# A change to a kernel

A Trainium2 kernel in raw Bass. Each change is traced through the code before it is run; then its result is given, and at the end why.

## The inputs

From the reference program:

~~~python
D_MODEL = 1024
BATCH = 1
SEQ = 2048
DEPTH = 2
CHUNK = 64
N_A_LAYERS = DEPTH // 2
N_B_LAYERS = DEPTH - N_A_LAYERS
RET_HEADS = 4
RET_QK_DIM = D_MODEL // RET_HEADS
RET_V_DIM = 2 * RET_QK_DIM
RET_WIDTH = RET_HEADS * RET_V_DIM
SWA_HEADS = 16
SWA_KV_HEADS = 2
SWA_GROUP = SWA_HEADS // SWA_KV_HEADS
SWA_HEAD_DIM = 64
SWA_WIDTH = SWA_HEADS * SWA_HEAD_DIM
WINDOW = 128
WINDOW_CHUNKS = WINDOW // CHUNK
ROPE_THETA = 10000.0
EPS = 1e-6
NEG_INF = -1e30
kernel_name = "yoco_retention_swa_sink_hybrid"
_drawn_inputs = setup_inputs
def setup_inputs(seed: int = 0) -> dict:
    key = jax.random.key(seed)
    ks = jax.random.split(key, 12)
    f32 = jnp.float32
    x = jax.random.normal(ks[0], (BATCH, SEQ, D_MODEL), f32)
    ret_norm = 1.0 + 0.02 * jax.random.normal(ks[1], (N_A_LAYERS, D_MODEL), f32)
    ret_w_in = jax.random.normal(ks[2], (N_A_LAYERS, D_MODEL, 2 * D_MODEL + 2 * RET_WIDTH), f32) * D_MODEL ** -0.5
    ret_w_out = jax.random.normal(ks[3], (N_A_LAYERS, RET_WIDTH, D_MODEL), f32) * RET_WIDTH ** -0.5
    kv_norm = 1.0 + 0.02 * jax.random.normal(ks[4], (D_MODEL,), f32)
    w_kv = jax.random.normal(ks[5], (D_MODEL, 2 * SWA_KV_HEADS * SWA_HEAD_DIM), f32) * D_MODEL ** -0.5
    swa_norm = 1.0 + 0.02 * jax.random.normal(ks[6], (N_B_LAYERS, D_MODEL), f32)
    swa_w_in = jax.random.normal(ks[7], (N_B_LAYERS, D_MODEL, 2 * SWA_WIDTH), f32) * D_MODEL ** -0.5
    swa_sinks = 2.0 + jax.random.normal(ks[8], (N_B_LAYERS, SWA_HEADS), f32)
    swa_w_out = jax.random.normal(ks[9], (N_B_LAYERS, SWA_WIDTH, D_MODEL), f32) * SWA_WIDTH ** -0.5
    final_norm = 1.0 + 0.02 * jax.random.normal(ks[10], (D_MODEL,), f32)
    return {"x": x, "ret_norm": ret_norm, "ret_w_in": ret_w_in, "ret_w_out": ret_w_out,
            "kv_norm": kv_norm, "w_kv": w_kv, "swa_norm": swa_norm, "swa_w_in": swa_w_in,
            "swa_sinks": swa_sinks, "swa_w_out": swa_w_out, "final_norm": final_norm}
def setup_inputs(seed=0):
    import zlib
    import numpy as np
    out = dict(_drawn_inputs(seed))
    spreads = {}
    factors = {'kv_norm': 8.0, 'swa_norm': 8.0, 'swa_sinks': 8.0, 'final_norm': 2.923}
    for name, (base, spread) in spreads.items():
        noise = np.random.default_rng([zlib.crc32(name.encode()), seed]).standard_normal(out[name].shape)
        drawn = base * np.exp(spread * noise) if base else spread * noise
        out[name] = __import__('jax').numpy.asarray(drawn.astype(out[name].dtype))
    for name, factor in factors.items():
        out[name] = (out[name] * factor).astype(out[name].dtype)
    return out
~~~

## The kernel

This version passes the check below. Parts that the changes do not touch are left out, as marked.

~~~python
from contextlib import ExitStack
import numpy as np
import concourse.bass as bass
from concourse import mybir
F32 = mybir.dt.float32
F32R = mybir.dt.float32r
I32 = mybir.dt.int32
ALU = mybir.AluOpType
ACT = mybir.ActivationFunctionType
AX_X = mybir.AxisListType.X
P = 128
SEQ, D = 2048, 1024
BT = 512
BLOCKS = SEQ // BT
TT = BT // P
KT = D // P
HEADS, DK, DV = 4, 256, 512
RC = 128
SH, SKV, SD = 16, 2, 64
# ... lines 20 to 24 left out
CHUNK = 2048
HEAD_CHUNKS = 8
POST_CHUNKS = 14
KV, Q0, Q1, O0 = 0, 1, 5, 10
GATE_CHUNK = [3, 3, 4, 4, 7, 7, 8, 9]
# ... lines 30 to 39 stand in the diff
        self.section, self.b, self.h = section, b, h
    def __call__(self, c, n):
        if self.section == "start":
            return n * c.unit
        base = c.credit + n
# ... lines 45 to 51 stand in the diff
def build(nc, x, x_t, stream, rope_a, rope_b, mask, ident, ret_cols, gains, sinks, fnorm, out):
    with ExitStack() as ctx:
        def sb(name, shape, dt=F32):
            return ctx.enter_context(nc.sbuf_tensor(name, shape, dt))
# ... lines 56 to 66 stand in the diff
        state = sb("state", [P, HEADS * 2 * DV])
        kwin = sb("kwin", [P, SKV, 10, CH])
# ... lines 69 to 85 left out
        xrstd = sb("xrstd", [P, 4])
# ... lines 87 to 102 left out
        fr = sb("fr", [P, 12288], F32R)
        qhl = [fr[:, i * 1024:(i + 1) * 1024].rearrange("p (d t) -> p d t", d=2) for i in range(2)]
        khl = [fr[:, 2048 + i * 1024:2048 + (i + 1) * 1024].rearrange("p (d t) -> p d t", d=2) for i in range(2)]
        shl = [fr[:, 2048 + i * 1024:2048 + i * 1024 + BT] for i in range(2)]
        kthl = [fr[:, 4096 + i * 1024:4096 + (i + 1) * 1024].rearrange("p (t d) -> p t d", t=TT) for i in range(2)]
# ... lines 108 to 113 stand in the diff
        rot = ff[:, 0:1024].rearrange("p (d t) -> p d t", d=2)
        sinp = ff[:, 1024:2048].rearrange("p (d t) -> p d t", d=2)
        on = ff[:, 0:2048].rearrange("p (t e) -> p t e", t=TT)
        sg = ff[:, 2048:4096].rearrange("p (t e) -> p t e", t=TT)
        krot = ff[:, 4096:5120].rearrange("p (d t) -> p d t", d=2)
# ... lines 119 to 124 stand in the diff
        qrot = ff[:, 9216:9728]
        qsin = ff[:, 9728:10240]
# ... lines 127 to 137 left out
        w_ready = [count(f"w_ready{i}", head=4, post=7, unit=16) for i in range(2)]
        w_stored = [count(f"w_stored{i}", head=4, post=7, unit=16) for i in range(2)]
        w_used = count("w_used", head=8, post=14, credit=2)
        ropes_loaded = count("ropes_loaded", post=2, unit=16, credit=2)
        x_loaded = count("x_loaded", post=1, unit=16, credit=1)
        out_stored = count("out_stored", post=4, unit=16, credit=1)
# ... lines 144 to 181 left out
        a_new = count("state_new", head=4, credit=1)
# ... lines 183 to 185 left out
        o_mm = count("o_tile", head=4, credit=1)
# ... lines 187 to 193 left out
        g_mm = count("g_tile", head=3)
        g_silu = count("g_silu", head=4)
        y_done = count("y_done", head=4)
        yt_mm = count("y_transposed", head=4)
# ... lines 198 to 204 stand in the diff
        k_tr = count("shared_k_transposed", post=1)
        k_carry = count("k_carried", post=1)
# ... lines 207 to 237 left out
        o2_mm = count("window_out_tile", post=6)
# ... lines 239 to 245 stand in the diff
        def chunk_view(c, kt):
            return [w[c % 2].rearrange("p (k n) -> p k n", k=kt) for w in (whi, wlo)]
        def chunk_gain(n):
# ... lines 249 to 251 left out
            if c == KV:
                return 1, 0, KT, CHUNK
# ... lines 254 to 259 stand in the diff
            def width(n):
                return CHUNK // 2 if n - HEADS * HEAD_CHUNKS in HALF_CHUNKS else CHUNK
            def raw_source(n):
                post = n - HEADS * HEAD_CHUNKS
                row = n - (post > HALF_CHUNKS[0])
                first = CHUNK // 2 if post == HALF_CHUNKS[1] else 0
# ... lines 266 to 270 left out
            for n in range(BLOCK_CHUNKS):
# ... lines 272 to 274 left out
                if n == 0:
                    for dst, src in ((idt[:, :], ident), (rcol[:, :], ret_cols), (tri[:, :], mask), (sink[:, :, :], sinks)):
                        sp.dma_start(dst, src).then_inc(consts.sem, 16)
# ... lines 278 to 280 left out
            for i in range(2):
                sp.wait_ge(w_stored[i].sem, 16 * (BLOCK_CHUNKS // 2))
# ... lines 283 to 297 stand in the diff
                pool.memset(junk[:, n:n + 1], 0.0).then_inc(c.sem, c.credit * c.unit)
            pool.memset(junk[:, len(credited):len(credited) + 1], 0.0).then_inc(inits.sem, 1)
# ... lines 300 to 304 left out
            def x_root(n):
                cols = slice(4, 16) if n else slice(0, 4)
# ... lines 307 to 311 left out
            def round_chunk(n):
                pool.wait_ge(w_loaded[n % 2].sem, 16 * (n // 2 + 1))
                pool.wait_ge(w_used.sem, n + 1)
# ... lines 315 to 321 stand in the diff
                    for k in range(kts):
                        ins = pool.tensor_scalar(hi[:, k, :], src[:, k, :], gain[:, norm, first_kt + k:first_kt + k + 1], 1.0, ALU.mult, ALU.mult)
                ins.then_inc(w_hi.sem, 1)
# ... lines 325 to 339 left out
            for c in range(POST_CHUNKS):
                round_chunk(HEADS * HEAD_CHUNKS + c)
# ... lines 342 to 354 stand in the diff
                pool.wait_ge(ms_done.sem, at(ms_done, 2 + t))
                pool.tensor_tensor(rstd[:, t:t + 1], ms[:, t:t + 1], mhalf[:, 0:1], ALU.pow).then_inc(rstd_done.sem, 1)
        @block.tensor
        def _(pe):
            def three(dst, lhs, rhs, start, stop):
                pe.matmul(dst, lhs[0], rhs[0], start=start, stop=False)
                pe.matmul(dst, lhs[0], rhs[1], start=False, stop=False)
                return pe.matmul(dst, lhs[1], rhs[0], start=False, stop=stop)
            def over_tokens(t, bank, c, width, xs, first_kt, kts, start, stop):
                w = chunk_view(c, kts)
                for k in range(kts):
                    tok = slice(t * P, (t + 1) * P)
                    mm = three(ps[:, bank, 0:width], [v[:, first_kt + k, tok] for v in xs],
                               [v[:, k, 0:width] for v in w], start and k == 0, stop and k == kts - 1)
                return mm
            xs = [xhi, xlo]
            def w_wait(at, c):
                pe.wait_ge(w_ready[c % 2].sem, at(w_ready[c % 2], c // 2 + 1))
            def next_rms_row(at, bank):
                pe.wait_ge(xdiag_done.sem, at(xdiag_done, 1))
                for t in range(TT):
                    mm = pe.matmul(ps[:, bank, t * P:(t + 1) * P], rdiag[:, t, :], idt[:, :], start=True, stop=True)
                mm.then_inc(xrow_mm.sem, 1)
# ... lines 378 to 389 stand in the diff
                                pe.wait_ge(x_lo.sem, at(x_lo, n + 1 - KT))
                            for f in range(2):
                                mm = three(ps[:, 2 * c + f, :], [v[:, k, f * P:(f + 1) * P] for v in w],
                                           [v[:, k, :] for v in xs], n == 0, n == KT - 1)
                        mm.then_inc(w_used.sem, 1)
# ... lines 395 to 399 left out
                    for t in range(TT):
                        if t % 2 == 0:
                            pe.wait_ge(rope_mul.sem, at(rope_mul, t + 2))
                        mm = over_tokens(t, t, 2, DV, xs, 0, 4, True, False)
# ... lines 404 to 469 left out
                    if last:
                        pe.wait_ge(a_new.sem, at(a_new, 4))
                        gate_first_half(0)
                    cross(3, False)
                    if not last:
                        pe.wait_ge(a_new.sem, at(a_new, 4))
# ... lines 476 to 507 stand in the diff
                    for t in range(TT):
                        tr = pe.transpose(ps[:, k, t * P:(t + 1) * P], hres[:, t, k * P:(k + 1) * P], idt[:, :])
                    tr.then_inc(ht_done.sem, 1)
                w_wait(at, KV)
                w = chunk_view(KV, KT)
                for k in range(KT):
                    if k in (0, 4, 5, 6, 7):
                        pe.wait_ge(x_lo.sem, at(x_lo, max(k + 1, 4)))
                    for t in range(TT):
                        mm = three(ps[:, t, 0:256], [v[:, k, t * P:(t + 1) * P] for v in xs],
# ... lines 518 to 520 left out
                def query_tile(i, half, t):
                    mm = over_tokens(t, (4 if i == 0 else 0) + t, Q0 + half, BT, xs, 4 * half, 4, half == 0, half == 1)
# ... lines 523 to 665 left out
        def _(act):
# ... lines 667 to 706 left out
                    act.wait_ge(fin.sem, Place("post", blk)(fin, t + 1))
                    act.dma_start(out[bass.ds(blk * BT + t * P, P), :], hres[:, t, :]).then_inc(out_stored.sem, 16)
            def one_block(b, first, last):
                def one_head(h, seam=False):
# ... lines 711 to 746 left out
                        act.wait_ge(out_stored.sem, Place("post", b - 1)(out_stored, 4))
# ... lines 748 to 753 left out
                    def yt_to_hi(t):
                        act.wait_ge(yt_mm.sem, at(yt_mm, t + 1))
                        act.activation(ythl[0][:, :, t * P:(t + 1) * P], ps[:, 4 + t, :].rearrange("p (e c) -> p e c", e=4),
                                       ACT.Copy).then_inc(yt_hi.sem, 1)
                    act.wait_ge(o_bias.sem, at(o_bias, 1))
# ... lines 759 to 773 stand in the diff
                else:
                    one_head(0, True)
# ... lines 776 to 802 left out
                def gate_silu(f):
                    act.wait_ge(g2_scaled.sem, at(g2_scaled, f + 1))
                    act.activation(sgt[:, f, :], sgt[:, f, :], ACT.Silu).then_inc(g2_silu.sem, 1)
# ... lines 806 to 858 left out
        def _(dve):
            def less_hi(dst, src, hi, c):
                return dve.tensor_tensor(dst, src, hi.bitcast(F32), ALU.subtract).then_inc(c.sem, 1)
# ... lines 862 to 875 left out
            def scale_ropes(at, bank):
                dve.wait_ge(ropes_loaded.sem, at(ropes_loaded, 2))
                dve.wait_ge(xrow_mm.sem, at(xrow_mm, 1))
                dve.tensor_tensor(cosa[:, :, :], cosa[:, :, :], ps[:, bank:bank + 1, :].broadcast_to([P, 2, BT]),
                                  ALU.mult).then_inc(ropes_scaled.sem, 1)
            def next_lo(at, first, n):
                k = X_ORDER[n]
                dve.wait_ge(x_hi.sem, at(x_hi, first + n + 1))
                scaled_less_hi(xlo[:, k, :], xt[:, k, :], gain[:, 0, k:k + 1], xhi[:, k, :], x_lo)
# ... lines 885 to 891 stand in the diff
                    for k in range(kts):
                        ins = dve.scalar_tensor_tensor(lo[:, k, :], src[:, k, :], gain[:, norm, first_kt + k:first_kt + k + 1],
                                                       hi[:, k, :].bitcast(F32), ALU.mult, ALU.subtract)
                ins.then_inc(w_ready[n % 2].sem, 16)
# ... lines 896 to 909 left out
            def norm_tile(blk, t, roots):
                dve.wait_ge(rstd_done.sem, Place("post", blk)(rstd_done, roots))
                dve.scalar_tensor_tensor(hres[:, t, :], hres[:, t, :], rstd[:, t:t + 1], fn[:, :],
                                         ALU.mult, ALU.mult).then_inc(fin.sem, 1)
            def final_norm(blk):
# ... lines 915 to 924 stand in the diff
                    st = state[:, bass.ds(h * (2 * DV), 2 * DV)]
                    decay_of = rcol[:, bass.ds(h * 16 + 12, 1)]
                    r_flat = [r.rearrange("p d e -> p (d e)") for r in rhl]
                    def rope(n, dst):
                        both = [P, 2, BT]
                        dve.tensor_tensor(rot, ps[:, 2 * n:2 * n + 2, :], cosa[:, 0:1, :].broadcast_to(both), ALU.mult).then_inc(rope_mul.sem, 1)
# ... lines 931 to 933 left out
                        dve.tensor_tensor(dst[:, 1, :], rot[:, 1, :], sinp[:, 0, :], ALU.add).then_inc(rope_rot.sem, 1)
                    dve.wait_ge(ropes_scaled.sem, at(ropes_scaled, 0))
                    dve.wait_ge(w_used.sem, at(w_used, 1))
                    rope(0, rot)
                    dve.wait_ge(rope_rot.sem, at(rope_rot, 2))
                    dve.wait_ge(q_hi.sem, at(q_hi, 1))
# ... lines 940 to 945 stand in the diff
                    dve.wait_ge(rope_rot.sem, at(rope_rot, 4))
# ... lines 947 to 950 left out
                    if first:
# ... lines 952 to 957 stand in the diff
                    dve.wait_ge(s_mm.sem, at(s_mm, 1))
                    dve.tensor_tensor(smask.rearrange("p (c q) -> p c q", c=TT), ps[:, 4, :].rearrange("p (c q) -> p c q", c=TT),
                                      tri[:, 0:RC].unsqueeze(1).broadcast_to([P, TT, RC]), ALU.mult).then_inc(s_masked.sem, 1)
                    dve.wait_ge(s_masked.sem, at(s_masked, 1))
                    dve.wait_ge(s_hi.sem, at(s_hi, 1))
# ... lines 963 to 968 stand in the diff
                    def state_update(c, times=1):
                        dve.wait_ge(u_mm.sem, at(u_mm, c + 1))
                        dve.wait_ge(r_lo.sem, at(r_lo, c + 1))
                        dve.scalar_tensor_tensor(st, st, decay_of, ps[:, 0:2, :].rearrange("p d e -> p (d e)"),
                                                 ALU.mult, ALU.add).then_inc(a_new.sem, times)
# ... lines 974 to 991 left out
                    if not last:
# ... lines 993 to 998 stand in the diff
                    dve.tensor_scalar(ov2[:, :], mv[:, :, 1], col(4), EPS, ALU.mult, ALU.add).then_inc(o_var.sem, 1)
                    dve.wait_ge(o_rstd.sem, at(o_rstd, 1))
                    dve.tensor_scalar(oscale[:, :], ors[:, :], col(8), None, ALU.mult).then_inc(o_scale.sem, 1)
                    dve.wait_ge(o_scale.sem, at(o_scale, 1))
# ... lines 1003 to 1009 stand in the diff
                        less_hi(ythl[1][:, :, t * P:(t + 1) * P], ps[:, 4 + t, :].rearrange("p (e c) -> p e c", e=4),
                                ythl[0][:, :, t * P:(t + 1) * P], yt_lo)
                    def add_to_h(n, t):
                        if t < 3:
                            dve.wait_ge(out_mm.sem, at(out_mm, 3 * n + t + 1))
# ... lines 1015 to 1045 stand in the diff
                else:
                    one_head(0, True)
                    with dve.Fori(1, HEADS) as h:
                        one_head(h)
                n0 = HEADS * HEAD_CHUNKS
# ... lines 1051 to 1219 left out
                else:
# ... lines 1221 to 1233 left out
                    mean_square_of(3)
# ... lines 1235 to 1242 stand in the diff
        inv = (1.0 / (np.float32(10000.0) ** (np.arange(0, dim, 2, dtype=np.float32) / np.float32(dim)))).astype(np.float32)
# ... lines 1244 to 1252 left out
    cols = np.zeros((P, HEADS, 16))
    for h in range(HEADS):
        g = 1.0 - 2.0 ** (-5.0 - h)
        for t in range(TT):
            row = (t % 2) * P + np.arange(P)
# ... lines 1258 to 1270 left out
        for base in (2 * D, 2 * D + HEADS * DV):
# ... lines 1272 to 1275 left out
    rows = inputs["swa_w_out"][0].reshape(SKV, SH // SKV, SD, D).transpose(1, 0, 2, 3).reshape(D, D)
# ... lines 1277 to 1283 left out
    stream = np.concatenate([c.reshape(P, CHUNK) for c in chunks], axis=0)
# ... lines 1285 to 1304 left out
~~~

## The check

Each version is built for the chip and then run in the instruction-level simulator with its race detector on. The run must end, and the outputs must be finite and agree with the reference within bounds. A version can fail by a data race, a semaphore race, a deadlock, NaN or inf, wrong values, a read of memory that it has not written, or a refusal by the build. The simulator fills memory that was never written with NaN and refuses most reads of bytes that still belong to an earlier tile.

## Change 1, to the kernel above

~~~diff
--- before.py
+++ after.py
@@ -30,10 +30,17 @@
 HALF_CHUNKS = (8, 9)
 STEP_CHUNK = {0: 6, 3: 7, 7: 8, 10: 9, 12: 10, 15: 11}
 BLOCK_CHUNKS = HEADS * HEAD_CHUNKS + POST_CHUNKS
+HALF = CHUNK // 2
+T1, T4, T3, T2 = 0, 1, 2, 3
+LATE_FIRST = (2, 3, 0, 1)
+A11, A12, A22, S1, S2, S3, S4 = range(7)
+HI_ORDER = (A22, S1, A11, A12, S3, S2, S4)
+LO_ORDER = (A22, A11, A12)
+SUM_ORDER = (S1, S3, S2, S4)
 class Count:
-    def __init__(self, sem, head=0, post=0, unit=1, credit=0):
+    def __init__(self, sem, head=0, post=0, unit=1, credit=0, since=0):
         self.sem, self.head, self.post = sem, head, post
-        self.unit, self.credit = unit, credit
+        self.unit, self.credit, self.since = unit, credit, since
         self.total = HEADS * head + post
 class Place:
     def __init__(self, section, b=0, h=None):
@@ -45,7 +52,7 @@
         if self.section == "post":
             base += HEADS * c.head
         assert base > 0
-        value = self.b * (c.total * c.unit) + base * c.unit
+        value = self.b * (c.total * c.unit) + (base - c.since * c.total) * c.unit
         if self.section == "head" and c.head:
             value = value + self.h * (c.head * c.unit)
         return value
@@ -56,11 +63,14 @@
         def count(name, **kw):
             return Count(ctx.enter_context(nc.semaphore(name)), **kw)
         ps = ctx.enter_context(nc.psum_tensor("ps", [P, 8, 512], F32))
-        raw = [sb(f"raw{i}", [P, CHUNK]) for i in range(2)]
+        with nc.sbuf_tensor("raw", [P, 2, CHUNK], F32) as raw_pair:
+            raw = [raw_pair[:, i, :] for i in range(2)]
+        sx = sb("sx", [P, 2, CHUNK], F32R)
         whl = [sb(f"whl{i}", [P, 2, CHUNK], F32R) for i in range(2)]
         whi = [w[:, 0, :] for w in whl]
         wlo = [w[:, 1, :] for w in whl]
         split_w = nc.dram_tensor("split_w", [BLOCK_CHUNKS * P, 2, CHUNK], F32, kind="Internal").ap()
+        comb_w = nc.dram_tensor("comb_w", [HEADS * 4 * P, 2, HALF], F32, kind="Internal").ap()
         hres = sb("hres", [P, TT, D])
         xhi = sb("xhi", [P, KT, BT], F32R)
         xlo = sb("xlo", [P, KT, BT], F32R)
@@ -108,6 +118,11 @@
         vhl = [fr[:, 6144 + i * 2048:6144 + (i + 1) * 2048].rearrange("p (t e) -> p t e", t=TT) for i in range(2)]
         ythl = [fr[:, 6144 + i * 2048:6144 + (i + 1) * 2048].rearrange("p (e t) -> p e t", e=4) for i in range(2)]
         rhl = [fr[:, 10240 + i * 1024:10240 + (i + 1) * 1024].rearrange("p (d e) -> p d e", d=2) for i in range(2)]
+        spots = (6144, 6656, 7168, 7680, 2048, 2560, 4096)
+        apart = (2048, 2048, 2048, 2048, 1024, 1024, 1024)
+        ahl = [[fr[:, at + i * gap:at + i * gap + 512].rearrange("p (t n) -> p t n", t=2) for i in range(2)]
+               for at, gap in zip(spots, apart)]
+        t4hl = fr[:, 10240:12288].rearrange("p (l n) -> p l n", l=2)
         y2hl = [fr[:, i * 4096:(i + 1) * 4096].rearrange("p (k t) -> p k t", k=KT) for i in range(2)]
         pthl = [fr[:, 8192 + i * 1024:8192 + (i + 1) * 1024].rearrange("p (a c) -> p a c", a=2) for i in range(2)]
         ff = sb("ff", [P, 10240])
@@ -119,6 +134,10 @@
         smask = ff[:, 5120:5120 + BT]
         qt = ff[:, 0:4096].rearrange("p (i n f c) -> p i n f c", i=2, n=NCH, f=4)
         sgt = ff[:, 4096:8192].rearrange("p (f t) -> p f t", f=KT)
+        asum = {S1: ff[:, 4096:4608], S2: ff[:, 4608:5120], S3: ff[:, 5120:5632], S4: ff[:, 5632:6144]}
+        asum = {k: v.rearrange("p (t n) -> p t n", t=2) for k, v in asum.items()}
+        usum = [sg[:, 2 * i:2 * i + 2, :] for i in range(2)]
+        stage = ff[:, 6144:10240].rearrange("p (l n) -> p l n", l=2)
         probs = ff[:, 8192:9216].rearrange("p (a j k) -> p a j k", a=2, j=4)
         rrow = cosa[:, 0, :]
         rdiag = ff[:, 8704:9216].rearrange("p (t k) -> p t k", t=TT)
@@ -198,7 +217,22 @@
         yt_hi = count("yt_hi", head=4)
         yt_lo = count("yt_lo", head=4)
         out_mm = count("out_tile", head=6)
-        h_add = count("h_added", head=8, credit=5)
+        h_add = count("h_added", head=16, credit=9)
+        comb_raw = count("comb_raw_loaded", head=2, unit=16, since=1)
+        comb_sum = count("comb_sums", head=4, since=1)
+        comb_hi = count("comb_hi", head=2, since=1)
+        comb_lo = count("comb_lo", head=2, since=1)
+        comb_stored = count("comb_stored", head=4, unit=16, since=1)
+        t_loaded = [count(f"comb_loaded{q}", head=1, unit=16, since=1) for q in range(4)]
+        b22_loaded = count("b22_loaded", head=1, unit=16, since=1)
+        sx_used = count("sx_used", head=1, since=1, credit=1)
+        p_mm = count("product", head=4, since=1)
+        p1_copied = count("product_copied", head=1, since=1)
+        a21_copied = count("y_part_copied", head=1, since=1)
+        a_sum = count("y_sums", head=4, since=1)
+        a_hi = count("y_parts_hi", head=7, since=1)
+        a_lo = count("y_parts_lo", head=3, since=1)
+        s_parts_lo = count("y_sums_lo", head=4, since=1)
         kv_mm = count("kv_tile", post=3)
         k_parts = count("k_rope_products", post=2)
         k_rot = count("k_rotated", post=2)
@@ -239,7 +273,7 @@
         h2_add = count("h_added_window", post=8, credit=5)
         fin = count("final_normed", post=4)
         nprev_set = count("nprev_set", post=1, credit=1)
-        credited = [w_used, out_stored, a_new, o_mm, h_add, h2_add, nprev_set]
+        credited = [w_used, out_stored, a_new, o_mm, h_add, h2_add, nprev_set, sx_used]
         INITS, CONSTS = 6, 4
         passed = ctx.enter_context(nc.semaphore("waits_passed"))
         block = ctx.enter_context(nc.Block())
@@ -254,6 +288,9 @@
             if c in (Q0, Q0 + 1, Q1, Q1 + 1):
                 return 2, 4 * ((c - Q0) % 2), 4, CHUNK
             return 2, 0, KT, CHUNK // 2 if c in HALF_CHUNKS else CHUNK
+        def y_part(a):
+            row, col = {A11: (4, 0), A12: (4, 256), A22: (6, 256)}[a]
+            return ps[:, row:row + 2, col:col + 256]
         @block.sync
         def _(sp):
             sp.dma_start(gain[:, :, :], gains).then_inc(gain_loaded.sem, 16)
@@ -283,15 +320,53 @@
             def load_split(at, c, src, width):
                 sp.wait_ge(w_used.sem, at(w_used, c - 1))
                 sp.dma_start(whl[c % 2][:, :, 0:width].bitcast(F32), src).then_inc(w_ready[c % 2].sem, 16)
-            with sp.Fori(1, BLOCKS) as b:
-                with sp.Fori(0, HEADS) as h:
+            def one_block(b, combine):
+                def one_head(h):
                     at = Place("head", b, h)
-                    for c in range(HEAD_CHUNKS):
-                        load_split(at, c, split_w[bass.ds(h * (HEAD_CHUNKS * P) + c * P, P), :, :], CHUNK)
+                    def split_rows(c):
+                        return split_w[bass.ds(h * (HEAD_CHUNKS * P) + c * P, P), :, :]
+                    def load_comb(dst, q):
+                        if combine:
+                            sp.wait_ge(comb_stored.sem, at(comb_stored, 2 if q in (T1, T4) else 4))
+                        sp.dma_start(dst.bitcast(F32), comb_w[bass.ds(h * (4 * P) + q * P, P), :, :]).then_inc(t_loaded[q].sem, 16)
+                    def load_sx():
+                        load_comb(sx[:, :, 0:HALF], T3)
+                        sp.dma_start(sx[:, :, HALF:].bitcast(F32), split_rows(7)[:, :, HALF:]).then_inc(b22_loaded.sem, 16)
+                    def store_comb(i):
+                        sp.wait_ge(comb_lo.sem, at(comb_lo, i + 1))
+                        for j in range(2):
+                            sp.dma_start(comb_w[bass.ds(h * (4 * P) + (2 * i + j) * P, P), :, :],
+                                         stage[:, :, j * HALF:(j + 1) * HALF]).then_inc(comb_stored.sem, 16)
+                    for c in range(6):
+                        load_split(at, c, split_rows(c), CHUNK)
+                        if c == 1:
+                            sp.wait_ge(sx_used.sem, at(sx_used, 0))
+                            if combine:
+                                for i in range(2):
+                                    n = 6 + i
+                                    sp.dma_start(raw[i], stream[bass.ds(h * (HEAD_CHUNKS * P) + n * P, P), :]).then_inc(comb_raw.sem, 16)
+                            else:
+                                load_sx()
+                        if c == 4 and combine:
+                            store_comb(0)
+                    if combine:
+                        store_comb(1)
+                        load_sx()
+                    sp.wait_ge(o_mm.sem, at(o_mm, 4))
+                    load_comb(t4hl, T4)
+                    for c, q, first in ((6, T1, 0), (7, T2, HALF)):
+                        sp.wait_ge(w_used.sem, at(w_used, c - 1))
+                        load_comb(whl[c % 2][:, :, 0:HALF], q)
+                        sp.dma_start(whl[c % 2][:, :, HALF:].bitcast(F32),
+                                     split_rows(6)[:, :, first:first + HALF]).then_inc(w_ready[c % 2].sem, 16)
+                for h in range(HEADS):
+                    one_head(h)
                 at = Place("post", b)
                 for c in range(POST_CHUNKS):
                     n = HEADS * HEAD_CHUNKS + c
                     load_split(at, c, split_w[n * P:(n + 1) * P, :, 0:width(n)], width(n))
+            for b in range(1, BLOCKS):
+                one_block(b, b == 1)
         @block.gpsimd
         def _(pool):
             for n, c in enumerate(credited):
@@ -315,7 +390,7 @@
                 if n >= 2:
                     pool.wait_ge(w_stored[n % 2].sem, 16 * (n // 2))
                 if chunk_gain(n) is None:
-                    ins = pool.tensor_scalar(whi[n % 2], raw[n % 2][:, :], 1.0, 1.0, ALU.mult, ALU.mult)
+                    ins = pool.tensor_scalar(whi[n % 2], raw[n % 2], 1.0, 1.0, ALU.mult, ALU.mult)
                 else:
                     norm, first_kt, kts, width = chunk_gain(n)
                     hi, src = [v[:, 0:width].rearrange("p (k n) -> p k n", k=kts) for v in (whi[n % 2], raw[n % 2])]
@@ -342,13 +417,28 @@
                 if c == Q0:
                     h_root(Place("post", 0), 1)
             h_root(Place("post", 0), 2)
-            with pool.Fori(1, BLOCKS - 1) as b:
-                with pool.Fori(0, HEADS) as h:
+            def round_comb(at, i):
+                if i == 0:
+                    pool.wait_ge(comb_sum.sem, at(comb_sum, 4))
+                else:
+                    pool.wait_ge(comb_stored.sem, at(comb_stored, 2))
+                pool.tensor_scalar(stage[:, 0, :].bitcast(F32R), raw[i], 1.0, 1.0, ALU.mult, ALU.mult).then_inc(comb_hi.sem, 1)
+            def y_sums_lo(at):
+                for n, a in enumerate(SUM_ORDER):
+                    pool.wait_ge(a_hi.sem, at(a_hi, HI_ORDER.index(a) + 1))
+                    pool.tensor_tensor(ahl[a][1], asum[a], ahl[a][0].bitcast(F32), ALU.subtract).then_inc(s_parts_lo.sem, 1)
+            for b in range(1, BLOCKS - 1):
+                for h in range(HEADS):
+                    if b == 1:
+                        round_comb(Place("head", b, h), 0)
+                        round_comb(Place("head", b, h), 1)
                     o_root(Place("head", b, h))
+                    y_sums_lo(Place("head", b, h))
                 h_root(Place("post", b), 1)
                 h_root(Place("post", b), 2)
-            with pool.Fori(0, HEADS) as h:
+            for h in range(HEADS):
                 o_root(Place("head", BLOCKS - 1, h))
+                y_sums_lo(Place("head", BLOCKS - 1, h))
             at = Place("post", BLOCKS - 1)
             h_root(at, 1)
             for t in range(TT):
@@ -378,12 +468,14 @@
             def one_block(b, first, last):
                 def one_head(h, begin=False):
                     at = Place("head", b, h)
-                    pe.wait_ge(h_add.sem, at(h_add, -4))
+                    pe.wait_ge(h_add.sem, at(h_add, -8))
                     pe.wait_ge(h2_add.sem, at(h2_add, -4))
                     if not begin:
                         pe.wait_ge(ropes_scaled.sem, at(ropes_scaled, 0))
                     for c in (0, 1):
                         w_wait(at, c)
+                        if c == 1:
+                            pe.wait_ge(h_add.sem, at(h_add, -4))
                         w = chunk_view(c, KT)
                         for n, k in enumerate(X_ORDER):
                             if c == 0:
@@ -476,32 +568,83 @@
                         gate_first_half(0)
                     gate_first_half(1)
                     def transpose_y(t):
-                        pe.wait_ge(y_done.sem, at(y_done, t + 1))
+                        pe.wait_ge(y_done.sem, at(y_done, 1 + (t if first else LATE_FIRST.index(t))))
                         for e in range(4):
                             tr = pe.transpose(ps[:, 4 + t, e * P:(e + 1) * P], on[:, t, e * P:(e + 1) * P], idt[:, :])
                         tr.then_inc(yt_mm.sem, 1)
-                    w_wait(at, 5)
-                    for t in range(TT):
-                        over_tokens(t, t, 5, DV, xs, 4, 4, False, True).then_inc(g_mm.sem if t < 3 else w_used.sem, 1)
-                        if t >= 1:
-                            transpose_y(t - 1)
-                    for n in range(2):
-                        w_wait(at, 7 + n - 1)
-                        w = chunk_view(6 + n, 4)
+                    def product(lhs, w, bank, done):
+                        w = [v.rearrange("p (e n) -> p e n", e=2) for v in w]
+                        for t in range(2):
+                            for e in range(2):
+                                mm = three(ps[:, bank + t, :], [v[:, t, e * P:(e + 1) * P] for v in ahl[lhs]],
+                                           [v[:, e, :] for v in w], e == 0, e == 1)
+                        mm.then_inc(done.sem, 1)
+                    def halves_of(w, half):
+                        return [w[:, i, half * HALF:(half + 1) * HALF] for i in range(2)]
+                    def part_wait(a):
+                        if a in asum:
+                            pe.wait_ge(s_parts_lo.sem, at(s_parts_lo, SUM_ORDER.index(a) + 1))
+                        else:
+                            pe.wait_ge(a_lo.sem, at(a_lo, LO_ORDER.index(a) + 1))
+                    def comb_wait(q):
+                        pe.wait_ge(t_loaded[q].sem, at(t_loaded[q], 1))
+                    def winograd():
+                        w_wait(at, 5)
+                        for n, t in enumerate(LATE_FIRST):
+                            over_tokens(t, t, 5, DV, xs, 4, 4, False, True).then_inc(g_mm.sem if n < 3 else w_used.sem, 1)
+                            if n >= 1:
+                                transpose_y(LATE_FIRST[n - 1])
+                        comb_wait(T4)
+                        part_wait(A22)
+                        pe.wait_ge(g_silu.sem, at(g_silu, 4))
+                        product(A22, halves_of(t4hl, 0), 0, p_mm)
+                        transpose_y(LATE_FIRST[3])
+                        comb_wait(T1)
+                        part_wait(S1)
+                        product(S1, halves_of(whl[0], 0), 2, p_mm)
+                        w_wait(at, 6)
+                        part_wait(A11)
+                        product(A11, halves_of(whl[0], 1), 6, w_used)
+                        comb_wait(T2)
+                        part_wait(S2)
+                        pe.wait_ge(h_add.sem, at(h_add, 1))
+                        product(S2, halves_of(whl[1], 0), 0, p_mm)
+                        comb_wait(T3)
+                        part_wait(S3)
+                        pe.wait_ge(h_add.sem, at(h_add, 3))
+                        product(S3, halves_of(sx, 0), 2, p_mm)
+                        w_wait(at, 7)
+                        part_wait(A12)
+                        pe.wait_ge(h_add.sem, at(h_add, 6))
+                        product(A12, halves_of(whl[1], 1), 6, w_used)
+                        pe.wait_ge(b22_loaded.sem, at(b22_loaded, 1))
+                        part_wait(S4)
+                        product(S4, halves_of(sx, 1), 4, sx_used)
+                    if first:
+                        w_wait(at, 5)
                         for t in range(TT):
-                            pe.wait_ge(yt_lo.sem, at(yt_lo, t + 1))
-                            for e in range(4):
-                                mm = three(ps[:, 4 * n + t, :], [v[:, e, t * P:(t + 1) * P] for v in ythl],
-                                           [v[:, e, :] for v in w], e == 0, e == 3)
-                            mm.then_inc(out_mm.sem if t < 3 else w_used.sem, 1)
-                            if n == 0 and t == 0:
-                                transpose_y(3)
+                            over_tokens(t, t, 5, DV, xs, 4, 4, False, True).then_inc(g_mm.sem if t < 3 else w_used.sem, 1)
+                            if t >= 1:
+                                transpose_y(t - 1)
+                        for n in range(2):
+                            w_wait(at, 7 + n - 1)
+                            w = chunk_view(6 + n, 4)
+                            for t in range(TT):
+                                pe.wait_ge(yt_lo.sem, at(yt_lo, t + 1))
+                                for e in range(4):
+                                    mm = three(ps[:, 4 * n + t, :], [v[:, e, t * P:(t + 1) * P] for v in ythl],
+                                               [v[:, e, :] for v in w], e == 0, e == 3)
+                                mm.then_inc(out_mm.sem if t < 3 else w_used.sem, 1)
+                                if n == 0 and t == 0:
+                                    transpose_y(3)
+                    else:
+                        winograd()
                 if first:
                     one_head(0, True)
                 with pe.Fori(1 if first else 0, HEADS) as h:
                     one_head(h)
                 at = Place("post", b)
-                pe.wait_ge(h_add.sem, at(h_add, -4))
+                pe.wait_ge(h_add.sem, at(h_add, -8 if first else -2))
                 for k in range(KT):
                     if k == 4:
                         pe.wait_ge(h_add.sem, at(h_add, 0))
@@ -759,15 +902,43 @@
                     for t in range(TT):
                         act.activation(on[:, t, :], ps[:, 4 + t, :], ACT.Identity, scale=oscale[:, t:t + 1],
                                        bias=obias[:, t:t + 1]).then_inc(o_norm.sem, 1)
-                    for t in range(TT):
-                        if t < 3:
-                            act.wait_ge(g_mm.sem, at(g_mm, t + 1))
+                    def gate_silu(n):
+                        t = LATE_FIRST[n]
+                        if n < 3:
+                            act.wait_ge(g_mm.sem, at(g_mm, n + 1))
                         else:
                             act.wait_ge(w_used.sem, at(w_used, 6))
                         act.activation(sg[:, t, :], ps[:, t, :], ACT.Silu, scale=xrstd[:, t:t + 1]).then_inc(g_silu.sem, 1)
-                        if t >= 1:
-                            yt_to_hi(t - 1)
-                    yt_to_hi(3)
+                    def part_hi(a):
+                        if a in asum:
+                            act.wait_ge(a_sum.sem, at(a_sum, SUM_ORDER.index(a) + 1))
+                            src = asum[a]
+                        else:
+                            act.wait_ge(yt_mm.sem, at(yt_mm, 2 if a == A22 else 4))
+                            src = y_part(a)
+                        act.activation(ahl[a][0], src, ACT.Copy).then_inc(a_hi.sem, 1)
+                    if first:
+                        for t in range(TT):
+                            if t < 3:
+                                act.wait_ge(g_mm.sem, at(g_mm, t + 1))
+                            else:
+                                act.wait_ge(w_used.sem, at(w_used, 6))
+                            act.activation(sg[:, t, :], ps[:, t, :], ACT.Silu, scale=xrstd[:, t:t + 1]).then_inc(g_silu.sem, 1)
+                            if t >= 1:
+                                yt_to_hi(t - 1)
+                        yt_to_hi(3)
+                    else:
+                        gate_silu(0)
+                        gate_silu(1)
+                        gate_silu(2)
+                        part_hi(A22)
+                        act.activation(asum[S3], ps[:, 6:8, 0:256], ACT.Copy).then_inc(a21_copied.sem, 1)
+                        part_hi(S1)
+                        gate_silu(3)
+                        for a in HI_ORDER[2:]:
+                            part_hi(a)
+                        act.wait_ge(w_used.sem, at(w_used, 7))
+                        act.activation(usum[0], ps[:, 6:8, :], ACT.Copy).then_inc(p1_copied.sem, 1)
                 if first:
                     for h in range(HEADS):
                         one_head(h)
@@ -885,7 +1056,7 @@
             def split_chunk(n):
                 dve.wait_ge(w_hi.sem, n + 1)
                 if chunk_gain(n) is None:
-                    ins = dve.tensor_tensor(wlo[n % 2], raw[n % 2][:, :], whi[n % 2].bitcast(F32), ALU.subtract)
+                    ins = dve.tensor_tensor(wlo[n % 2], raw[n % 2], whi[n % 2].bitcast(F32), ALU.subtract)
                 else:
                     norm, first_kt, kts, width = chunk_gain(n)
                     lo, hi, src = [v[:, 0:width].rearrange("p (k n) -> p k n", k=kts) for v in (wlo[n % 2], whi[n % 2], raw[n % 2])]
@@ -915,10 +1086,25 @@
                 dve.wait_ge(fn_loaded.sem, Place("post", blk)(fn_loaded, 1))
                 for t in range(TT):
                     norm_tile(blk, t, 2)
-            def one_block(b, first, last):
+            def one_block(b, first, last, combine=False):
                 def one_head(h, seam=False):
                     at = Place("head", b, h)
                     n0 = h * HEAD_CHUNKS if first else None
+                    def comb_sums(i):
+                        b11, b21, b12, b22 = [raw[c][:, k * HALF:(k + 1) * HALF] for c in range(2) for k in range(2)]
+                        if i == 0:
+                            dve.wait_ge(comb_raw.sem, at(comb_raw, 2))
+                            steps = ((b11, b12, b11), (b12, b22, b12))
+                        else:
+                            dve.wait_ge(comb_sum.sem, at(comb_sum, 2))
+                            steps = ((b22, b22, b11), (b21, b21, b22))
+                        for n, (dst, plus, minus) in enumerate(steps):
+                            if i == 1 and n == 1:
+                                dve.wait_ge(comb_sum.sem, at(comb_sum, 3))
+                            dve.tensor_tensor(dst, plus, minus, ALU.subtract).then_inc(comb_sum.sem, 1)
+                    def comb_less_hi(i):
+                        dve.wait_ge(comb_hi.sem, at(comb_hi, i + 1))
+                        dve.tensor_tensor(stage[:, 1, :].bitcast(F32R), raw[i], stage[:, 0, :], ALU.subtract).then_inc(comb_lo.sem, 1)
                     if first and h > 0:
                         split_chunk(n0 + 1)
                     col = lambda n, m=1: rcol[:, bass.ds(h * 16 + n, m)]
@@ -940,6 +1126,8 @@
                     less_hi(qhl[1], rot, qhl[0], q_lo)
                     if first:
                         split_chunk(n0 + 2)
+                    if combine:
+                        comb_sums(0)
                     dve.wait_ge(q_lo.sem, at(q_lo, 1))
                     dve.wait_ge(w_used.sem, at(w_used, 2))
                     rope(1, krot)
@@ -952,6 +1140,8 @@
                         split_chunk(n0 + 3)
                     if seam:
                         final_norm(b - 1)
+                    if combine:
+                        comb_sums(1)
                     dve.wait_ge(kt_hi.sem, at(kt_hi, 1))
                     less_hi(kthl[1].rearrange("p t d -> p (t d)"), ps[:, 6:8, :].rearrange("p a c -> p (a c)"),
                             kthl[0].rearrange("p t d -> p (t d)"), kt_lo)
@@ -963,6 +1153,8 @@
                     less_hi(shl[1], smask, shl[0], s_lo)
                     if first:
                         split_chunk(n0 + 4)
+                    if combine:
+                        comb_less_hi(0)
                     for t in range(TT):
                         dve.wait_ge(v_hi.sem, at(v_hi, t + 1))
                         scaled_less_hi(vhl[1][:, t, :], ps[:, t, :], vcol[:, h, t:t + 1], vhl[0][:, t, :], v_lo)
@@ -993,6 +1185,8 @@
                         state_update(3)
                     if first:
                         split_chunk(n0 + 5)
+                    if combine:
+                        comb_less_hi(1)
                     statistics(2)
                     statistics(3)
                     dve.wait_ge(o_mv.sem, at(o_mv, 4))
@@ -1003,7 +1197,7 @@
                     dve.scalar_tensor_tensor(obias[:, :], mv[:, :, 0], -1.0, oscale[:, :], ALU.mult, ALU.mult).then_inc(o_bias.sem, 1)
                     def gate_y(t):
                         dve.wait_ge(o_norm.sem, at(o_norm, t + 1))
-                        dve.wait_ge(g_silu.sem, at(g_silu, t + 1))
+                        dve.wait_ge(g_silu.sem, at(g_silu, 1 + (t if first else LATE_FIRST.index(t))))
                         dve.tensor_tensor(on[:, t, :], on[:, t, :], sg[:, t, :], ALU.mult).then_inc(y_done.sem, 1)
                     def split_yt(t):
                         dve.wait_ge(yt_hi.sem, at(yt_hi, t + 1))
@@ -1015,31 +1209,94 @@
                         else:
                             dve.wait_ge(w_used.sem, at(w_used, 7 + n))
                         cols = hres[:, t, n * 512:(n + 1) * 512]
-                        dve.tensor_tensor(cols, cols, ps[:, 4 * n + t, :], ALU.add).then_inc(h_add.sem, 1)
+                        dve.tensor_tensor(cols, cols, ps[:, 4 * n + t, :], ALU.add).then_inc(h_add.sem, 2)
                     if first:
                         split_chunk(n0 + 6)
                     if first and h == 3:
                         dve.wait_ge(xsq_sum.sem, 4)
                         dve.tensor_scalar(xms[:, 4:16], xssq[:, 4:16], 1.0 / D, EPS, ALU.mult, ALU.add).then_inc(xms_done.sem, 1)
                     dve.wait_ge(x_loaded.sem, at(x_loaded, 0))
-                    gate_y(0)
-                    gate_y(1)
-                    split_yt(0)
-                    gate_y(2)
-                    split_yt(1)
-                    gate_y(3)
-                    split_yt(2)
-                    add_to_h(0, 0)
-                    split_yt(3)
+                    def y_sum(a):
+                        done = lambda k: dve.wait_ge(a_sum.sem, at(a_sum, SUM_ORDER.index(k) + 1))
+                        if a == S1:
+                            x0, x1, op = asum[S3], y_part(A22), ALU.add
+                        elif a == S3:
+                            dve.wait_ge(a_hi.sem, at(a_hi, HI_ORDER.index(A12) + 1))
+                            x0, x1, op = y_part(A11), asum[S3], ALU.subtract
+                        elif a == S2:
+                            done(S1)
+                            x0, x1, op = asum[S1], y_part(A11), ALU.subtract
+                        else:
+                            done(S2)
+                            x0, x1, op = y_part(A12), asum[S2], ALU.subtract
+                        dve.tensor_tensor(asum[a], x0, x1, op).then_inc(a_sum.sem, 1)
+                    def part_lo(a):
+                        if a == A22:
+                            dve.wait_ge(a21_copied.sem, at(a21_copied, 1))
+                        else:
+                            dve.wait_ge(a_hi.sem, at(a_hi, HI_ORDER.index(a) + 1))
+                        less_hi(ahl[a][1], asum[a] if a in asum else y_part(a), ahl[a][0], a_lo)
+                    def add_product(bank, rows, n, step):
+                        cols = hres[:, rows:rows + 2, n * 512:(n + 1) * 512]
+                        dve.tensor_tensor(cols, cols, ps[:, bank:bank + 2, :], ALU.add).then_inc(h_add.sem, step)
+                    def add_sum(u, rows, n, step):
+                        cols = hres[:, rows:rows + 2, n * 512:(n + 1) * 512]
+                        dve.tensor_tensor(cols, cols, usum[u], ALU.add).then_inc(h_add.sem, step)
+                    def grow_sum(u, bank, step):
+                        dve.tensor_tensor(usum[1 - u], usum[u], ps[:, bank:bank + 2, :], ALU.add).then_inc(h_add.sem, step)
+                    def added(n):
+                        dve.wait_ge(h_add.sem, at(h_add, n))
                     if first:
-                        split_chunk(n0 + 7)
-                    add_to_h(0, 1)
-                    add_to_h(0, 2)
-                    add_to_h(0, 3)
-                    if first:
-                        split_chunk(n0 + 8)
-                    for t in range(TT):
-                        add_to_h(1, t)
+                        gate_y(0)
+                        gate_y(1)
+                        split_yt(0)
+                        gate_y(2)
+                        split_yt(1)
+                        gate_y(3)
+                        split_yt(2)
+                        add_to_h(0, 0)
+                        split_yt(3)
+                        if first:
+                            split_chunk(n0 + 7)
+                        add_to_h(0, 1)
+                        add_to_h(0, 2)
+                        add_to_h(0, 3)
+                        if first:
+                            split_chunk(n0 + 8)
+                        for t in range(TT):
+                            add_to_h(1, t)
+                    else:
+                        gate_y(2)
+                        gate_y(3)
+                        gate_y(0)
+                        part_lo(A22)
+                        y_sum(S1)
+                        gate_y(1)
+                        dve.wait_ge(p_mm.sem, at(p_mm, 1))
+                        add_product(0, 2, 0, 1)
+                        y_sum(S3)
+                        part_lo(A11)
+                        y_sum(S2)
+                        part_lo(A12)
+                        y_sum(S4)
+                        dve.wait_ge(p_mm.sem, at(p_mm, 2))
+                        add_product(2, 2, 1, 1)
+                        add_product(2, 0, 1, 1)
+                        dve.wait_ge(p1_copied.sem, at(p1_copied, 1))
+                        add_sum(0, 0, 0, 1)
+                        dve.wait_ge(p_mm.sem, at(p_mm, 3))
+                        grow_sum(0, 0, 2)
+                        added(6)
+                        add_sum(1, 0, 1, 1)
+                        dve.wait_ge(p_mm.sem, at(p_mm, 4))
+                        grow_sum(1, 2, 1)
+                        added(8)
+                        add_sum(0, 2, 0, 2)
+                        add_sum(0, 2, 1, 2)
+                        dve.wait_ge(w_used.sem, at(w_used, 8))
+                        add_product(6, 0, 0, 2)
+                        dve.wait_ge(sx_used.sem, at(sx_used, 1))
+                        add_product(4, 0, 1, 2)
                 if first:
                     for h in range(HEADS):
                         one_head(h)
@@ -1235,8 +1492,8 @@
                     norm_tile(b, 2, 4)
                     norm_tile(b, 3, 5)
             one_block(0, True, False)
-            with dve.Fori(1, BLOCKS - 1) as b:
-                one_block(b, False, False)
+            for b in range(1, BLOCKS - 1):
+                one_block(b, False, False, b == 1)
             one_block(BLOCKS - 1, False, True)
 def tables():
     def rope(dim):
~~~

### Trace

1. The diff, in order.
- Constants: `HALF`, T and A/S names, orders. `Count` gains `since`; `Place` subtracts `since * total`.
- SBUF: `raw` becomes one scoped tensor, then `sx` (F32R, 16 KiB). DRAM: `comb_w`.
- Views: `ahl`, `t4hl` in `fr`; `asum`, `usum`, `stage` in `ff`.
- Semaphores: `h_add` becomes head=16, credit=9; 18 new ones; `sx_used` is credited.
- SP: loops unrolled, raw reload, `comb_w` stores and loads, T4/T1/T2/T3/B22 loads.
- Pool: `round_comb`, `y_sums_lo`. PE: `h_add` waits, `winograd` after block 0. ACT: `part_hi`, two PSUM copies. DVE: `comb_sums`, `comb_less_hi`, sums, new adds.

2. Algebra. Each output chunk has k=4, n=512, so its halves are B11,B21 and B12,B22. `comb_sums(0)` makes T1=B12-B11 in raw[0] half 0 and T3=B22-B12 in raw[1] half 0. `comb_sums(1)` makes T2=B22-T1, then T4=B21-T2. Stored rows 2i+j give q=0,1,2,3 = T1,T4,T3,T2, matching the constants. S1=A21+A22, S2=S1-A11, S3=A11-A21, S4=A12-S2. Adds: A22·T4 to rows 2, n 0; S1·T1 to rows 2 and 0, n 1; U1=A11·B11 to C11; U2=U1+S2·T2 to C12; U3=U2+S3·T3 to both lower blocks; A12·B21 to C11; S4·B22 to C12. This is Winograd's form with T4 negated. The second halves loaded are split_rows(6) 0:1024 = B11, then 1024:2048 = B21, and split_rows(7) 1024: = B22. All agree.

3. Does `raw` survive its scope? It is released before `sx`, of the same 16 KiB, is taken, so the two should share bytes. Block 0 finishes with raw before SP passes both `w_stored` waits of 16*23. In block 1 the raw DMA waits `sx_used` at 0: head 0 gives 4+(1-4)=1, the credit; head 1 gives 2, after S4's product. `load_sx` follows `comb_lo` 2, after the last raw read by Pool and DVE. Sharing is ordered.

4. `stage`, 6144:10240. `round_comb(1)` waits `comb_stored` 2 = 32, and the second pair of stores cannot be issued before that. Head h+1's first rounding follows its raw DMA, which SP issues after `load_comb` waited for 64. DVE's low half waits `comb_hi`. The post data in `sgt` and `rdiag` here precedes DVE's entry into the head; some of its readers are left out.

5. Same-engine DVE reads, since the Trainium skill's Vector page says its DRAIN does not make a read-after-write safe. `comb_sums(1)` waits 2, then 3. S2 waits for S1, S4 for S2. S1 reads the A21 copy after `a21_copied`. `less_hi` for A11 and A12 waits `a_hi`.

6. `h_add` by hand: totals after the adds are 1,2,3,4,6,7,8,10,12,14,16. Block 0: eight adds of 2 = 16. At -8, eight units are done: banks 0,1 were last read at 6, banks 2,3 at 8. PE's -4 before chunk 1 asks for 12, the last `usum[0]` read, before later `sg` writes. Post: n=0 columns are complete at 14, matching -2, and at 8 in block 0, matching -8. Within a head, `added(6)` covers C12 from unit 3, `added(8)` covers units 1, 2, 4 and 7. Across heads, unit 12 covers the lower rows; the current-head wait on 1 covers C11. C12's prior unit 16 against unit 3 needs a wait before bank 4 is reused; those PE lines are left out, and bank reuse there already requires it.

7. PSUM banks. The Trainium skill's PSUM page makes same-bank, same-quadrant access by two engines an error, even two reads. ACT copies A22 and A21 from banks 6,7; DVE waits `a21_copied`, and ACT then goes to SBUF or banks 0-3. A22's product in banks 0,1 waits `g_silu` 4. A11's product in banks 6,7 waits S1 low, after DVE's reads there. DVE touches banks 4,5 after `a_hi` 4, when ACT has left them. S2 in 0,1 waits `h_add` 1; S3 in 2,3 waits 3; A12 in 6,7 waits 6, past `p1_copied`; S4 in 4,5 waits S4 low, past all part reads. No overlap.

8. Can the engines block in a ring? ACT reaches A22 after three silus; PE gives `yt_mm` 2 within its third gate tile. DVE does gates 2,3,0, A22 low, S1; ACT then splits S1 and does the fourth silu after `w_used` 6. PE gets `g_silu` 4 and makes p_mm 1; gate 1 gives the last transpose. DVE after p_mm 1 waits `a_hi` 4, met by `yt_mm` 4. S4 is formed before p_mm 2 is awaited, so ACT reaches `w_used` 7. Then h_add 3 frees S3, p_mm 3 gives 6, and A12 runs. SP: stores precede the `o_mm` 4 wait, and chunks 0-5 are loaded by then. `store_comb(0)` needs the raw reloads, which SP issues before it, the four comb sums, Pool's rounding and score work. No ring.

9. `fr` reuse. `ahl` covers v at 6144:10240, k at 2048:4096 and kt at 4096:6144, all consumed by PE before the transposes ACT waits on. `t4hl` is rhl, loaded after `o_mm` 4; ACT passes `w_used` 7 before the next head. Pool's `asum` reads finish before S4's product, hence before DVE's `krot` write.

10. Weight slots. c=6 loads wait five uses, c=7 six. The next c=0 waits the seventh use, A11, after S1 read the other half; c=1 waits A12, after S2. T loads have private semaphores, so none counts for another.

11. Operands. Every new DVE sum has at most one PSUM input; Pool's new operands are SBUF; the new F32R lows and highs that ACT, DVE and Pool compute are written through F32R views. `junk` now needs column 8 (index 8); its width is left out, as are any other `h_add` readers.

12. Forecast: no printed line shows a fault. The riskiest new access is SP's write of `sx` over `raw`, closed by `sp.wait_ge(comb_lo.sem, at(comb_lo, i + 1))` and `sx_used`. What remains is the hidden lines: `junk` and unprinted `h_add` waits.

Verdict before the run: it passes the check (chance of passing: 77 in 100).

### Result

The version passed the check. It also gave the right result on a Trainium2 chip.

## Why change 1 passed

A near version failed with a data race:

~~~text
PsumBankConflict: PSUM bank conflict (core 0): DVE READ(ps) and the earlier Activation READ(ps) both use PSUM bank 6, partitions 0-31, and nothing orders them: the earlier instruction is Activation instruction #313 and engine DVE is only synchronized with Activation instructions through #312.
Prior Instruction I-7244 : ACT Activation out=[dt.float32@ff_set+5120:[[10240, 128], [1, 512]]] in=[dt.float32@ps_set+3072:[[4096, 128], [512, 2], [1, 256]], 0, 1, 0] func=ActivationFunctionType.Copy  update:S[y_part_copied]++1
[cut]
~~~

From that version to this one (the hunks that bear on the fault; 9 others are left out):

~~~diff
--- before.py
+++ after.py
@@ -1203,8 +1220,7 @@
                         done = lambda k: dve.wait_ge(a_sum.sem, at(a_sum, SUM_ORDER.index(k) + 1))
                         if a == S1:
-                            dve.wait_ge(a21_copied.sem, at(a21_copied, 1))
                             x0, x1, op = asum[S3], y_part(A22), ALU.add
                         elif a == S3:
-                            dve.wait_ge(yt_mm.sem, at(yt_mm, 4))
+                            dve.wait_ge(a_hi.sem, at(a_hi, HI_ORDER.index(A12) + 1))
                             x0, x1, op = y_part(A11), asum[S3], ALU.subtract
                         elif a == S2:
@@ -1216,12 +1232,19 @@
                         dve.tensor_tensor(asum[a], x0, x1, op).then_inc(a_sum.sem, 1)
                     def part_lo(a):
-                        dve.wait_ge(a_hi.sem, at(a_hi, HI_ORDER.index(a) + 1))
+                        if a == A22:
+                            dve.wait_ge(a21_copied.sem, at(a21_copied, 1))
+                        else:
+                            dve.wait_ge(a_hi.sem, at(a_hi, HI_ORDER.index(a) + 1))
                         less_hi(ahl[a][1], asum[a] if a in asum else y_part(a), ahl[a][0], a_lo)
-                    def add_product(bank, rows, n, ready):
-                        for t in range(2):
-                            c, k = ready[t]
-                            dve.wait_ge(c.sem, at(c, k))
-                            cols = hres[:, rows + t, n * 512:(n + 1) * 512]
-                            dve.tensor_tensor(cols, cols, ps[:, bank + t, :], ALU.add).then_inc(h_add.sem, 1)
+                    def add_product(bank, rows, n, step):
+                        cols = hres[:, rows:rows + 2, n * 512:(n + 1) * 512]
+                        dve.tensor_tensor(cols, cols, ps[:, bank:bank + 2, :], ALU.add).then_inc(h_add.sem, step)
+                    def add_sum(u, rows, n, step):
+                        cols = hres[:, rows:rows + 2, n * 512:(n + 1) * 512]
+                        dve.tensor_tensor(cols, cols, usum[u], ALU.add).then_inc(h_add.sem, step)
+                    def grow_sum(u, bank, step):
+                        dve.tensor_tensor(usum[1 - u], usum[u], ps[:, bank:bank + 2, :], ALU.add).then_inc(h_add.sem, step)
+                    def added(n):
+                        dve.wait_ge(h_add.sem, at(h_add, n))
                     if first:
                         gate_y(0)
~~~

The fragile place is PSUM banks 6 and 7 in the late heads. After its `A22` high-part read, ACT reads the same banks again: `act.activation(asum[S3], ps[:, 6:8, 0:256], ACT.Copy)`, counted by `a21_copied`. DVE's next use is `part_lo(A22)`, at columns 256 and up.

In the near version `part_lo` waited only on `a_hi`, here 1. The `a21_copied` wait stood later, in `y_sum(S1)`. The message names the ACT copy by its input and by `S[y_part_copied]`; DVE was ordered only through #312, likely the `A22` high part. The unnamed DVE read is likely the `less_hi` of `A22`.

The passing version has `if a == A22: dve.wait_ge(a21_copied.sem, at(a21_copied, 1))`. ACT runs in order, so that wait covers both ACT reads, and `y_sum(S1)` follows it. The deciding rule is in the message and in the Trainium skill's PSUM page: two engines on one bank and quadrant conflict, even reading disjoint columns.

Banks 4 and 5 had the same shape. The near `y_sum(S3)` waited only for `yt_mm` 4, so ACT could still be reading `A11` or `A12`; it now waits `a_hi` 4. That second conflict was not run. By the PSUM page the near version could also fail on a chip; not run.

The trace in hindsight. The forecast was right. Step 7 decided it: "DVE waits `a21_copied`" and "DVE touches banks 4,5 after `a_hi` 4" are the two orders the near version lacked.

Step 6 is false in "the current-head wait on 1 covers C11". PE's `at(h_add, 1)` wait comes after the products that give `p_mm` 2 and `w_used` 7, just before the one that gives `p_mm` 3. DVE's first C11 add, `add_sum(0, 0, 0, 1)`, comes earlier, after `p_mm` 2 and `p1_copied` 1. Its order after the previous head's unit 14 must come from elsewhere, as for C12 after unit 16; that part of step 6 rested on left-out PE lines.

Step 12 ranked the `sx` reuse as riskiest, while the near run broke in step 7's banks. The result settles the doubts of step 11 on the width of `junk` and the unprinted `h_add` waits for this version.

To carry over. When an engine makes a second read of a PSUM bank after the one its consumer waits for, check that another engine's access to that bank waits for the last read, even if both only read and their columns differ.
